# A change to a kernel

A Trainium2 kernel in raw Bass. Each change is traced through the code before it is run; then its result is given, and at the end why.

## The inputs

From the reference program:

~~~python
D_MODEL = 1024
BATCH = 1
SEQ = 512
DEPTH = 2
GRID_W = 64
CTX_LEN = 256
HEAD_DIM = 64
SCALE = HEAD_DIM ** -0.5
ROPE_HALF = HEAD_DIM // 2
ROPE_FREQS = HEAD_DIM // 4
ROPE_THETA = 10000.0
Q_BLOCK = 128
A_HEADS = 8
A_KV_HEADS = 2
B_HEADS = 8
B_KV_HEADS = 2
WINDOW = 128
C_HEADS = 8
NA_ROWS = 8
NA_COLS = 16
D_HEADS = 8
DECAY_LORA = 64
ICLR_LORA = 64
GATE_LORA = 128
GN_EPS = 64e-5
RMS_EPS = 1e-6
NEG_INF = -1e30
FFN_HIDDEN = -(-8 * D_MODEL // (3 * 256)) * 256
A_Q = A_HEADS * HEAD_DIM
A_KV = A_KV_HEADS * HEAD_DIM
B_Q = B_HEADS * HEAD_DIM
B_KV = B_KV_HEADS * HEAD_DIM
C_W = C_HEADS * HEAD_DIM
D_W = D_HEADS * HEAD_DIM
EVEN_WIDTHS = (A_Q, A_KV, A_KV, B_Q, B_KV, B_KV)
EVEN_IN = A_Q + 2 * A_KV + B_Q + 2 * B_KV
EVEN_MIX = A_Q + B_Q
D_SHIFT_W = 3 * D_W + DECAY_LORA + ICLR_LORA + GATE_LORA
ODD_IN = 3 * C_W + D_SHIFT_W
ODD_MIX = C_W + D_W
N_EVEN = (DEPTH + 1) // 2
N_ODD = DEPTH // 2
_first_inputs = first_inputs
_narrow_inputs = first_inputs
N_MOD = 6
def setup_inputs(seed=0):
    out = dict(first_inputs(seed))
    for name, value in second_inputs(seed + 1).items():
        if name != "x":
            out[name + "_2"] = value
    return out
def setup_inputs(seed=0):
    import zlib
    import numpy as np
    out = dict(_drawn_inputs(seed))
    spreads = {}
    factors = {'rpb_c': 3.354, 'ln_x_b': 2.758, 'norm_g_2': 3.632, 'ssd_conv_b_2': 7.589, 'ssd_d_2': 8.0}
    for name, (base, spread) in spreads.items():
        noise = np.random.default_rng([zlib.crc32(name.encode()), seed]).standard_normal(out[name].shape)
        drawn = base * np.exp(spread * noise) if base else spread * noise
        out[name] = jnp.asarray(drawn.astype(out[name].dtype))
    for name, factor in factors.items():
        out[name] = (out[name] * factor).astype(out[name].dtype)
    return out
~~~

## The kernel

This version passes the check below. Parts that the changes do not touch are left out, as marked.

~~~python
from contextlib import ExitStack, contextmanager
from dataclasses import dataclass
import numpy as np
import concourse.bass as bass
from concourse import mybir
F32 = mybir.dt.float32
F32R = mybir.dt.float32r
ALU = mybir.AluOpType
ACT = mybir.ActivationFunctionType
AX = mybir.AxisListType.X
P = 128
D = 1024
KD = D // P
CTX = 256
LAT = 512
TOK = CTX + LAT
FF = 2816
FT = FF // P
HD = 64
EPS = 1e-6
NEG = -1e30
# ... lines 22 to 24 left out
def stage(nc, *names):
    sems = [nc.alloc_semaphore(f"{n}_{nc.next_id()}") for n in names]
    with nc.Block() as block:
        yield (block, *sems)
    nc.clear_and_free_semaphores(sems)
    nc.all_engine_barrier()
def memory(nc, ctx):
    def sb(name, shape, dt=F32):
        return ctx.enter_context(nc.sbuf_tensor(f"{name}_{nc.next_id()}", shape, dt))
    def ps(name, shape):
        return ctx.enter_context(nc.psum_tensor(f"{name}_{nc.next_id()}", shape, F32))
# ... lines 36 to 95 left out
        return min(a for _, a, _, _ in self.streams)
    @property
    def lo(self):
        return min(t0 for _, _, t0, _ in self.streams)
# ... lines 100 to 143 left out
def stream(nc, xT, ones, lay, h, hidden, phases, norms, source=None, taps=None, mu=None):
# ... lines 145 to 149 left out
    W = TOK + (8 if conv else 4)
    Z0 = {0: 2, CTX: CTX + 6} if conv else {0: 1, CTX: CTX + 3}
    MARGIN = 4 if conv else 2
# ... lines 153 to 159 left out
    with ExitStack() as ctx:
        sb, ps = memory(nc, ctx)
# ... lines 162 to 165 left out
        square = [sb(f"square{j}", [P, TOK]) for j in range(2)]
        squares, rstd = sb("squares", [P, TOK]), sb("rstd", [P, TOK])
        eps = sb("eps", [P, 1])
# ... lines 169 to 179 left out
        with stage(nc, *names) as (block, *sems):
# ... lines 181 to 191 left out
            def _(sp):
                def load(p, i, s):
                    for j in range(2):
                        if not (p.g0 == 0 and is_step(i, 0)):
                            sp.wait_ge(S["w_ready"], 2 * i + (2 * p.g0 + j - 1))
                        sp.dma_start(staged[:, 0:p.KT, j * P:(j + 1) * P],
                                     p.w[:, :, bass.ds(i * p.stride + p.cols[j], P)]).then_inc(w_landed[j], 16)
                for p in phases:
                    steps_in(sp, p, lambda i, s: load(p, i, s))
# ... lines 201 to 342 left out
            def _(dve):
# ... lines 344 to 384 left out
                def finish(p, i, s):
# ... lines 386 to 417 left out
                    if USED[p.kind] == "in_used":
# ... lines 419 to 425 left out
                        for j in range(2):
                            if p.kind == "conv":
# ... lines 428 to 431 left out
                                tap, bias = taps
# ... lines 433 to 485 left out
            def _(pool):
# ... lines 487 to 496 left out
                def store(p, i, s):
                    for j in range(p.tiles):
                        rows = p.dram[bass.ds(i * (p.tiles * P) + (p.rows + j * P if p.kind == "store" else j * P), p.kept), :]
# ... lines 500 to 532 left out
def load_tokens(nc, xT, ident, parts):
    jobs = [(src, t, c0 + t) for src, c0 in parts for t in range(0, src.shape[0], P)]
    with ExitStack() as ctx:
        sb, ps = memory(nc, ctx)
        rows = [sb(f"rows{i}", [P, D]) for i in range(len(jobs))]
        turned = [ps(f"turned{i}", [P, 4, P]) for i in range(4)]
# ... lines 539 to 541 left out
            def _(sp):
                for i, (src, t, _) in enumerate(jobs):
                    sp.dma_start(rows[i][:], src[t:t + P, :]).then_inc(rows_ready, 16)
# ... lines 545 to 557 left out
            def _(dve):
                for i, (_, _, c) in enumerate(jobs):
                    for g in range(2):
                        n = 2 * i + g
                        dve.wait_ge(turned_ready, n + 1)
                        nc.vector.tensor_copy(xT[:, 4 * g:4 * g + 4, c:c + P], turned[n % 4][:]).then_inc(turned_used, 1)
def opening(nc, tables, ident, packs, conds, tokens, xT, w, b_cols, modT):
# ... lines 565 to 567 left out
    with ExitStack() as ctx:
        sb, ps = memory(nc, ctx)
# ... lines 570 to 572 left out
        turned = [ps(f"turned{i}", [P, 4, P]) for i in range(4)]
        small = [ps(f"small{i}", [P, P]) for i in range(2)]
        sums = ps("sums", [P, 2 * KD, 2])
# ... lines 576 to 578 left out
        with stage(nc, *names) as (block, *sems):
# ... lines 580 to 627 left out
            def _(act):
                act.wait_ge(S["cleared"], len(conds))
                act.wait_ge(S["vec_used"], 1)
                for i, cond in enumerate(conds):
                    for b in range(2):
                        op = nc.scalar.activation(cond[:, :, b], packs[0][0][:, KD * (2 * i + b):KD * (2 * i + b + 1)], ACT.Silu)
                    op.then_inc(S["cond_ready"], 1)
            @block.gpsimd
            def _(pool):
                for cond in conds:
                    nc.gpsimd.memset(cond[:], 0.0).then_inc(S["cleared"], 1)
                for v in range(1, len(packs)):
                    for r, n, src in packs[v][1]:
                        pool.dma_start(vectors[v][r:r + n, :], src).then_inc(S[f"vec_loaded{v}"], 16)
                for dst, src in tables[1:]:
                    pool.dma_start(dst[:], src).then_inc(S["tables_loaded"], 16)
            @block.vector
            def _(dve):
# ... lines 646 to 650 left out
                for s in range(n_mod):
# ... lines 652 to 654 left out
                    for i in AFTER[s]:
                        for g in range(2):
                            n, c = 2 * i + g, tokens[i][1]
                            dve.wait_ge(S["turned_ready"], n + 1)
                            nc.vector.tensor_copy(xT[:, 4 * g:4 * g + 4, c:c + P], turned[n % 4][:]).then_inc(S["turned_used"], 1)
                dve.wait_ge(S["summed"], 1)
# ... lines 661 to 663 left out
def modulation_columns(nc, ident, jobs):
    with ExitStack() as ctx:
        sb, ps = memory(nc, ctx)
        rows = [sb(f"rows{i}", [P, P]) for i in range(len(jobs))]
        turned = [ps(f"turned{i}", [P, P]) for i in range(len(jobs))]
        with stage(nc, "rows_loaded", "turned_ready") as (block, rows_loaded, turned_ready):
            @block.sync
            def _(sp):
                for i, (src, _, _, n0) in enumerate(jobs):
                    n = 6 * KD - n0
                    for b in range(2):
                        sp.dma_start(rows[i][b * n:(b + 1) * n, :], src[b, n0 * P:6 * D].rearrange("(n p) -> n p", p=P)
                                     ).then_inc(rows_loaded, 16)
            @block.tensor
            def _(pe):
                pe.wait_ge(rows_loaded, 32 * len(jobs))
                for i, (_, _, _, n0) in enumerate(jobs):
                    n = 2 * (6 * KD - n0)
                    nc.tensor.transpose(turned[i][:, 0:n], rows[i][0:n, :], ident[0:n, 0:n]).then_inc(turned_ready, 1)
            @block.vector
            def _(dve):
                for i, (_, b_cols, modT, n0) in enumerate(jobs):
                    n = 6 * KD - n0
                    dve.wait_ge(turned_ready, i + 1)
                    for b in range(2):
                        nc.vector.tensor_tensor(modT[:, n0:6 * KD, b], turned[i][:, b * n:(b + 1) * n], b_cols[:, n0:6 * KD], ALU.add)
def rms_scale(nc, xT, ones, gain):
    with ExitStack() as ctx:
        sb, ps = memory(nc, ctx)
        square = sb("square", [P, KD, LAT])
        rstd, std, eps = sb("rstd", [P, LAT]), sb("std", [P, LAT]), sb("eps", [P, 1])
        total = ps("total", [P, LAT])
        lat = slice(CTX, TOK)
        with stage(nc, "squared_even", "squared_odd", "eps_set", "summed", "std_ready", "rstd_ready") as (
                block, squared_even, squared_odd, eps_set, summed, std_ready, rstd_ready):
            @block.scalar
            def _(act):
                for k in range(0, KD, 2):
                    nc.scalar.activation(square[:, k, :], xT[:, k, lat], ACT.Square).then_inc(squared_even, 1)
                act.wait_ge(eps_set, 1)
                act.wait_ge(summed, 1)
                nc.scalar.activation(std[:], total[:], ACT.Sqrt, bias=eps[:, 0:1], scale=1.0 / D).then_inc(std_ready, 1)
            @block.tensor
            def _(pe):
                for k in range(KD):
                    pe.wait_ge(squared_odd if k % 2 else squared_even, k // 2 + 1)
                    mm = nc.tensor.matmul(total[:], ones[:], square[:, k, :], start=(k == 0), stop=(k == KD - 1))
                mm.then_inc(summed, 1)
            @block.vector
            def _(dve):
                nc.vector.memset(eps[:], EPS).then_inc(eps_set, 1)
                for k in range(1, KD, 2):
                    nc.vector.tensor_tensor(square[:, k, :], xT[:, k, lat], xT[:, k, lat], ALU.mult).then_inc(squared_odd, 1)
                dve.wait_ge(std_ready, 1)
                nc.vector.reciprocal(rstd[:], std[:]).then_inc(rstd_ready, 1)
                dve.wait_ge(rstd_ready, 1)
# ... lines 720 to 722 left out
def store_tokens(nc, xT, ident, out):
    with ExitStack() as ctx:
        sb, ps = memory(nc, ctx)
        rows = [sb(f"rows{i}", [P, D]) for i in range(LAT // P)]
        turned = [ps(f"turned{i}", [P, 4, P]) for i in range(4)]
        with stage(nc, "turned_ready", "turned_used", "stored") as (block, turned_ready, turned_used, stored):
            @block.tensor
            def _(pe):
                for n in range(2 * LAT // P):
                    if n >= 4:
                        pe.wait_ge(turned_used, n - 3)
                    c = CTX + n // 2 * P
                    for k in range(4):
                        tr = nc.tensor.transpose(turned[n % 4][:, k, :], xT[:, n % 2 * 4 + k, c:c + P], ident[:])
                    tr.then_inc(turned_ready, 1)
            @block.vector
            def _(dve):
                for n in range(2 * LAT // P):
                    dve.wait_ge(turned_ready, n + 1)
                    nc.vector.tensor_copy(rows[n // 2][:, n % 2 * 512:n % 2 * 512 + 512], turned[n % 4][:]
                                          ).then_inc(turned_used, 1)
            @block.sync
            def _(sp):
                for i in range(LAT // P):
# ... lines 747 to 844 stand in the diff
    q0: int
    pieces: tuple
    keys: tuple
    edges: tuple = ()
    biased: int = -1
    @property
    def width(self):
        return P * len(self.keys)
def whole_tile(i, biased=False):
# ... lines 854 to 866 left out
def attention(nc, ident, heads, qk, q_row, k_row, per_kv, v, v_row, mix, mix_row, tiles, edge=None, sinks=None, near=None, beside=None, tables=()):
# ... lines 868 to 874 left out
    with ExitStack() as ctx:
        sb, ps = memory(nc, ctx)
# ... lines 877 to 885 left out
        ntop, total, share = ([sb(f"{n}{s}", [P, 1]) for s in range(2)] for n in ("ntop", "total", "share"))
        bias = [sb(f"bias{s}", [P, 14, HD]) for s in range(2)] if near is not None else None
# ... lines 888 to 897 left out
        with stage(nc, "q_loaded0", "q_loaded1", "kv_loaded0", "kv_loaded1", "bias_loaded0", "bias_loaded1", "w_loaded0", "w_loaded1",
# ... lines 899 to 920 left out
            def _(sp):
                def load_kv(g):
# ... lines 923 to 928 left out
                    sp.dma_start(vT[s][:], v[v_row + g * HD:v_row + (g + 1) * HD, :]).then_inc(kv_loaded[s], 16)
                def load_q(h):
# ... lines 931 to 935 left out
                    if near is not None:
                        after(sp, adjusted, (h - 1) * per_head)
                        for r in range(2):
                            sp.dma_start(bias[s][HD * r:HD * r + HD, :, :], near[h, :, 1 - r:15 - r, :]).then_inc(bias_loaded[s], 16)
# ... lines 940 to 942 left out
                for h in range(heads):
                    if h == 0:
                        load_kv(0)
                        load_q(0)
                        for table, origin in tables:
                            sp.dma_start(table[:], origin).then_inc(tables_loaded, 16)
# ... lines 949 to 1041 left out
            def _(dve):
# ... lines 1043 to 1052 left out
                def top(n):
# ... lines 1054 to 1056 left out
                    if sinks is not None:
                        nc.vector.tensor_copy(b[:, t.width:t.width + 1], sinks[:, h:h + 1]).then_inc(adjusted, 1)
                    for c, side in t.edges:
                        nc.vector.tensor_tensor(b[:, c:c + P], b[:, c:c + P], edge[:, side, :], ALU.add).then_inc(adjusted, 1)
# ... lines 1061 to 1069 left out
                def scale(n):
                    p = n % 2
                    dve.wait_ge(exp_ready, n + 1)
                    nc.vector.reciprocal(share[p][:], total[p][:]).then_inc(share_ready, 1)
# ... lines 1074 to 1082 left out
                if tables:
                    dve.wait_ge(tables_loaded, 16 * len(tables))
# ... lines 1085 to 1100 left out
            def _(act):
                def cast_k(g):
# ... lines 1103 to 1105 left out
                    nc.scalar.copy(k_hi[s][:], k_raw[s][:]).then_inc(k_hi_ready, 1)
                def cast_q(h):
# ... lines 1108 to 1110 left out
                    nc.scalar.mul(q2[s][:, lo:TOK], q_raw[s][:, lo:TOK], HD ** -0.5).then_inc(q_hi, 1)
                def copy_v(g, part):
# ... lines 1113 to 1116 left out
                    nc.scalar.copy(vrow[g % 2][:, ks, :], aux[:, 0:(ks.stop - ks.start) * HD]).then_inc(v_ready, 1)
# ... lines 1118 to 1125 left out
                def copy_probs(n):
# ... lines 1127 to 1130 left out
                    into = ctx_T[s][:, :, t.q0:t.q0 + P] if t.q0 < CTX else None
# ... lines 1132 to 1137 left out
                    for c, k, m in runs:
                        dst = into if into is not None else lat_T[s][:, k:k + m, t.q0 - CTX:t.q0 - CTX + P]
                        op = nc.scalar.copy(dst, probsT_ps[:, c * P:(c + m) * P].rearrange("p (k q) -> p k q", q=P))
                    op.then_inc(probsT_copied, 1)
                def copy_out(h, m, t0, tn):
# ... lines 1143 to 1146 left out
                    nc.scalar.copy(outT[s][:, t0:t0 + tn], out_ps[0:HD, 0:tn]).then_inc(out_copied, 1)
                def finish(h, q):
                    if lat0 and q == 1:
                        copy_out(h, 0, 0, CTX)
                    if q == QT - (2 if lat0 else 1):
                        copy_out(h, 1 if lat0 else 0, CTX, LAT)
# ... lines 1153 to 1171 left out
            def _(pool):
# ... lines 1173 to 1177 left out
                def store_out(h):
                    pool.wait_ge(out_copied, (h + 1) * (2 if lat0 else 1))
                    pool.dma_start(mix[mix_row + h * HD:mix_row + (h + 1) * HD, lo:TOK], outT[h % 2][:, lo:TOK]).then_inc(stored[h % 2], 16)
                for h in range(heads):
                    if h:
                        if beside:
                            store_mod(h - 1)
                        store_out(h - 1)
                if beside:
                    store_mod(heads - 1)
                store_out(heads - 1)
                for s in range(2):
# ... lines 1190 to 1199 stand in the diff
RW = 512
CH = 64
NCH = TOK // CH
def rwkv_features(nc, mixed, w2, a2, g2, cols, block_ones, reset_table, arrays, dec, bonus, gate, beside):
    reset, reset_src = reset_table
    (kk_c, ka_c, rk_c, w0_c, a0_c) = cols
    TILES = RW // P
    RATE = float(np.exp(-0.5))
    UNITS = 4
    w_mod, cond, mod_rows, _ = beside
# ... lines 1210 to 1212 left out
    with ExitStack() as ctx:
        sb, ps = memory(nc, ctx)
# ... lines 1215 to 1227 left out
        parts = ((0, 512), (512, 256))
        with stage(nc, "lora_loaded", "lora_ready", "loaded0", "loaded1", "reset_loaded", "kk_in", "kk_squared", "kk_summed", "kk_root",
# ... lines 1230 to 1237 left out
            loaded, sums, exps, four = (loaded0, loaded1), (sums0, sums1), (exps0, exps1), (four0, four1)
# ... lines 1239 to 1246 left out
            def _(sp):
# ... lines 1248 to 1250 left out
                def load(m):
# ... lines 1252 to 1321 left out
            def _(act):
                def squares(m):
                    act.wait_ge(kk_in, m + 1)
                    after(act, kk_summed, m)
                    nc.scalar.activation(sq[:], kk[m % 2][:], ACT.Square).then_inc(kk_squared, 1)
                def root(m):
                    act.wait_ge(kk_summed, m + 1)
                    nc.scalar.activation(nrm[m % 2][:], Z[:, 0:TOK], ACT.Sqrt).then_inc(kk_root, 1)
# ... lines 1330 to 1416 left out
            def _(pool):
                def store(m, d):
                    pool.wait_ge(four[d], m + 1)
                    pool.wait_ge(exps[d], m + 1)
                    for n, t in enumerate((alpha[d], beta[d], kappa[d], rho[d])):
                        pool.dma_start(arrays[d, n, m * P:(m + 1) * P, :], t[:]).then_inc(stored[d], 16)
                    pool.dma_start(dec[d, m * P:(m + 1) * P, :], wc[d][:]).then_inc(stored[d], 16)
# ... lines 1424 to 1444 left out
def rwkv_chunks(nc, ident, masks_table, arrays, mixed, dec, ys):
# ... lines 1446 to 1449 left out
    with ExitStack() as ctx:
        sb, ps = memory(nc, ctx)
        slots = lambda n, shape: [[sb(f"{n}{s}{d}", shape) for d in range(2)] for s in range(2)]
        two = lambda n, shape: [sb(f"{n}{d}", shape) for d in range(2)]
        ar, be, ka = slots("ar", [P, H, 2, CH]), slots("be", [P, H, CH]), slots("ka", [P, H, CH])
# ... lines 1455 to 1469 left out
        with stage(nc, *names) as (block, *sems):
# ... lines 1471 to 1474 left out
            eye = masks[:, 0, 9, :]
# ... lines 1476 to 1496 left out
            def _(sp):
                def heads(t, cols):
                    return t.rearrange("(h k) t -> k h t", k=P)[:, :, cols]
                def load(i, s, latent):
# ... lines 1501 to 1773 left out
        sb, ps = memory(nc, ctx)
        y = [[sb(f"y{s}{n}", [P, LAT]) for n in range(4)] for s in range(2)]
        total, centred, square, std, out = ([sb(f"{n}{s}", [P, LAT]) for s in range(2)]
                                            for n in ("total", "centred", "square", "std", "out"))
        eps = sb("eps", [P, 1])
# ... lines 1779 to 1786 left out
            def _(sp):
                def load(i, s, first):
                    if not first:
                        sp.wait_ge(ready, i - 1)
                    for n, src in enumerate((ys[0], ys[1], bonus, gate)):
                        sp.dma_start(y[s][n][:], src[bass.ds(i * P, P), :]).then_inc(loaded[s], 16)
                steps_of(sp, TILES, load)
            @block.tensor
            def _(pe):
                def step(i, s, first):
                    pe.wait_ge(total_ready, i + 1)
                    nc.tensor.matmul(mean_ps[s][:], block_ones[:], total[s][:], start=True, stop=True).then_inc(mean_ready, 1)
                    pe.wait_ge(square_ready, i + 1)
                    nc.tensor.matmul(var_ps[s][:], block_ones[:], square[s][:], start=True, stop=True).then_inc(var_ready, 1)
                steps_of(pe, TILES, step)
            @block.scalar
            def _(act):
                act.wait_ge(eps_set, 1)
                def step(i, s, first):
                    act.wait_ge(centred_ready, i + 1)
                    nc.scalar.activation(square[s][:], centred[s][:], ACT.Square).then_inc(square_ready, 1)
                    act.wait_ge(var_ready, i + 1)
                    nc.scalar.activation(std[s][:], var_ps[s][:], ACT.Sqrt, bias=eps[:, 0:1], scale=1.0 / HD).then_inc(std_ready, 1)
                steps_of(act, TILES, step)
# ... lines 1811 to 1833 left out
            def _(pool):
                def store(i, s, first):
                    pool.wait_ge(ready, i + 1)
                    pool.dma_start(mix[bass.ds(i * P + row0, P), CTX:TOK], out[s][:]).then_inc(stored[s], 16)
                steps_of(pool, TILES, store)
                for s in range(2):
                    pool.wait_ge(stored[s], 16 * TILES // 2)
# ... lines 1841 to 1845 left out
    jobs = [(m, d) for m in range(2) for d in range(2)]
    with ExitStack() as ctx:
        sb, ps = memory(nc, ctx)
# ... lines 1849 to 1937 left out
            def _(pool):
                for i, (m, d) in enumerate(jobs):
                    pool.wait_ge(ready, i + 1)
                    for n in range(3):
                        pool.dma_start(arrays[d, n, m * P:(m + 1) * P, :], outs[n][:]).then_inc(stored, 16)
                    pool.dma_start(dec[d, m * P:(m + 1) * P, :], wc[:]).then_inc(stored, 16)
                pool.wait_ge(stored, 64 * len(jobs))
# ... lines 1945 to 1948 left out
        sb, ps = memory(nc, ctx)
# ... lines 1950 to 2076 left out
                def store(i, s, latent, first):
                    pool.wait_ge(o_c, 2 * i + 2)
                    for d in range(2):
                        pool.dma_start(ys[d].rearrange("(h v) t -> v h t", v=GV)[:, :, bass.ds(order(i, d, latent) * CH, CH)],
                                       o[s][d][:]).then_inc(stored[s], 16)
# ... lines 2082 to 2086 left out
        sb, ps = memory(nc, ctx)
        y0, y1, r, square, std, out = ([sb(f"{n}{s}", [P, TOK]) for s in range(2)] for n in ("y0", "y1", "r", "sq", "std", "out"))
        eps = sb("eps", [P, 1])
        total = [ps(f"total{s}", [P, 1024]) for s in range(2)]
# ... lines 2091 to 2096 left out
            def _(sp):
                def load(i, s, first):
                    if not first:
                        sp.wait_ge(ready, i - 1)
                    for dst, src in ((y0[s], ys[0][bass.ds(i * P, P), :]), (y1[s], ys[1][bass.ds(i * P, P), :]),
                                     (r[s], proj[bass.ds(i * P + AB_R, P), :])):
                        sp.dma_start(dst[:], src).then_inc(loaded[s], 16)
                steps_of(sp, GH, load)
            @block.tensor
            def _(pe):
                def step(i, s, first):
                    pe.wait_ge(squared, i + 1)
                    for t0, tn in ((0, 512), (512, 256)):
                        mm = nc.tensor.matmul(total[s][:, t0:t0 + tn], ones[:], square[s][:, t0:t0 + tn], start=True, stop=True)
                    mm.then_inc(summed, 1)
                steps_of(pe, GH, step)
# ... lines 2113 to 2140 left out
            def _(pool):
                def store(i, s, first):
                    pool.wait_ge(ready, i + 1)
                    pool.dma_start(mix[bass.ds(i * P, P), :], out[s][:]).then_inc(stored[s], 16)
                steps_of(pool, GH, store)
                for s in range(2):
                    pool.wait_ge(stored[s], 16 * GH // 2)
def gmlp(nc, ident, ones, proj, spatial_w, spatial_b, gain, mix):
    G = 4
    NT = TOK // P
    parts = ((0, 512), (512, 256))
    with ExitStack() as ctx:
        sb, ps = memory(nc, ctx)
        u, v = sb("u", [P, G, TOK]), sb("v", [P, G, TOK])
        square = sb("square", [P, G, TOK])
        mean, std, vt = sb("mean", [P, TOK]), sb("std", [P, TOK]), sb("vt", [P, NT, P])
        w, wt, bias = sb("w", [P, G, P]), sb("wt", [P, G, P]), sb("bias", [P, G, P])
        eps = sb("eps", [P, 1])
        sums = ps("sums", [P, 1024])
        turned = ps("turned", [P, 1024])
# ... lines 2161 to 2166 left out
            def _(sp):
                for dst, row in ((v, AB_G), (u, AB_U)):
                    sp.dma_start(dst[:], proj[row:row + G * P, :].rearrange("(g p) t -> p g t", p=P)).then_inc(loaded, 16)
                sp.dma_start(w[:], spatial_w.rearrange("g t s -> t g s")).then_inc(loaded, 16)
                sp.dma_start(bias[:], spatial_b.rearrange("(o g) t -> o g t", o=1).to_broadcast([P, G, P])).then_inc(loaded, 16)
# ... lines 2172 to 2246 left out
            def _(pool):
                pool.wait_ge(ready, G)
                pool.dma_start(mix[GVW:GVW + G * P, :].rearrange("(g p) t -> p g t", p=P), u[:]).then_inc(stored, 16)
                pool.wait_ge(stored, 16)
SI, SG, SH, SN = 2048, 4, 8, 128
GW = SI // SG
SC = 128
NSC = TOK // SC
SCC = CTX // SC
SSD_B, SSD_C, SSD_DT, SSD_Z = 2048, 2560, 3072, 3136
def ssd_steps(nc, ident, proj, dt_bias, a_log, reset_table, by_token, acum):
    reset, reset_src = reset_table
    R = 2 * SG * SH
    nac, eac, dtt, drt = by_token
    with ExitStack() as ctx:
        sb, ps = memory(nc, ctx)
        raw, mag, dt, da, c, e, rest = (sb(n, [R, TOK]) for n in ("raw", "mag", "dt", "da", "c", "e", "rest"))
        bias, a, one = sb("bias", [R, 1]), sb("a", [R, 1]), sb("one", [R, 1])
        turned = [ps(f"turned{n}", [P, NSC, R]) for n in range(3)]
# ... lines 2266 to 2315 left out
            def _(pe):
                pe.wait_ge(all_ready, 1)
                for n, src in enumerate((c, dt, rest)):
                    for k in range(NSC):
                        tr = nc.tensor.transpose(turned[n][:, k, :], src[:, k * SC:(k + 1) * SC], ident[0:R, 0:R])
                    tr.then_inc(turned_ready, 1)
def ssd_groups(nc, ident, mask_table, by_token, acum, xbc, skip_table, ys):
# ... lines 2323 to 2328 left out
    with ExitStack() as ctx:
        sb, ps = memory(nc, ctx)
# ... lines 2331 to 2342 left out
        with stage(nc, *names) as (block, *sems):
# ... lines 2344 to 2424 left out
            def _(act):
                def group(g, first):
# ... lines 2427 to 2444 left out
                    for w, (d, j, c) in enumerate(work):
                        s = w % 2
                        act.wait_ge(rows_loaded[s], g * (8 * NW) + 16 * (w // 2 + 1))
                        if j < NSC - 1:
                            if not (first and w < 2):
                                act.wait_ge(S["faded_c"], g * (NW - 2) + (w - 1))
                            edge = (SC - 1) * (1 - d)
                            nc.scalar.activation(last[d][:], rows[s][:, :, edge], ACT.Exp).then_inc(S["last_c"], 1)
                        if j >= SCC:
# ... lines 2454 to 2458 left out
                            for h in range(SH):
                                op = nc.scalar.activation(decay[d][:, h], shifted[d][:, h], ACT.Exp,
                                                          bias=nac[:, c, bass.ds(g * SH + (d * (SG * SH) + h), 1)])
# ... lines 2462 to 2465 left out
            def _(pool):
# ... lines 2467 to 2492 left out
                def store(g, m):
# ... lines 2494 to 2568 left out
def ssd_readout(nc, ident, ones, ys, proj, gain, out):
    T = GW // P
    with ExitStack() as ctx:
        sb, ps = memory(nc, ctx)
        y0, y1, z = ([sb(f"{n}{s}", [P, 4, 512]) for s in range(2)] for n in ("y0", "y1", "z"))
        scaled_rows = [sb(f"scaled_rows{s}", [P, T, LAT]) for s in range(2)]
        gated, square = sb("gated", [P, T, LAT]), sb("square", [P, T, LAT])
        std = [sb(f"std{s}", [P, LAT]) for s in range(2)]
        eps = sb("eps", [P, 1])
        turned = [ps(f"turned{t}", [P, LAT]) for t in range(T)]
        total = [ps(f"total{s}", [P, LAT]) for s in range(2)]
        def row_order(tile):
            return tile.rearrange("p (r c) -> p c r", c=64)
        with stage(nc, "eps_set", "loaded0", "loaded1", "sum_ready", "turned_ready", "silu_ready", "gated_ready", "squared",
# ... lines 2583 to 2636 left out
            def _(dve):
# ... lines 2638 to 2647 left out
                for g in range(SG):
# ... lines 2649 to 2660 left out
                    dve.wait_ge(std_ready, g + 1)
                    nc.vector.reciprocal(std[s][:], std[s][:]).then_inc(rstd_ready, 1)
                    dve.wait_ge(rstd_ready, g + 1)
                    dve.wait_ge(gated_ready, T * g + T)
                    if g >= 2:
                        dve.wait_ge(ready, g - 1)
# ... lines 2667 to 2679 left out
def build(nc, a, out):
    def dram(name, shape):
        return nc.dram_tensor(name, shape, F32, kind="Internal").ap()
    proj = dram("proj", (5184, TOK))
    mix = dram("mix", (D, TOK))
    rot = dram("rot", (1536, TOK))
# ... lines 2686 to 2695 left out
    with ExitStack() as ctx:
        sb, _ = memory(nc, ctx)
        xT = sb("xT", [P, KD, TOK])
        ident, ones, block_ones = sb("ident", [P, P]), sb("ones", [P, P]), sb("block_ones", [P, P])
# ... lines 2700 to 2711 left out
        norm_mix, norm_ffn, norm_out, norm_2, norm_out_2, qk_gains, mu = packed(
# ... lines 2713 to 2746 left out
        def stored(h, w, col0, ncols, lay, lat_only=False, **more):
# ... lines 2748 to 2770 left out
        def between(modT, gain, w_out, w_ffn, next_modT, next_gain, phases_of, by_column=False, **more):
            with ExitStack() as inner:
# ... lines 2773 to 2776 left out
                stream(nc, xT, ones, BOTH, h, hidden, phases + phases_of(h, 1),
                       [(modT, gain, SHIFT_FFN, SCALE_FFN, False), (next_modT, next_gain, SHIFT_MIX, SCALE_MIX, by_column)],
                       source=mix, **more)
        def last_of_block(modT, gain, w_out, w_ffn, final, hidden=None):
            with ExitStack() as inner:
                sb, _ = memory(nc, inner)
                h = Halves(sb, "h", [P, KD, ONLY_LAT.width])
                source = None if hidden else mix
                hidden = hidden or Halves(sb, "hidden", [P, KD, LAT])
                phases = out_phases(w_out, hidden, modT, ONLY_LAT, "x_ready" if source is not None else "")
                stream(nc, xT, ones, ONLY_LAT, h, hidden, phases + ffn_phases(h, hidden, *w_ffn, modT, ONLY_LAT),
                       [(modT, gain, SHIFT_FFN, SCALE_FFN, False)], source=source)
            rms_scale(nc, xT, ones, final)
# ... lines 2790 to 2798 stand in the diff
            attention(nc, ident, 8, proj, 0, 512, 1, proj, 1024, mix, 0, TILES_NEAR, near=a["neighbour_bias"], beside=products_of(second[0], 0))
            with ExitStack() as inner:
                sb, _ = memory(nc, inner)
                reset, masks = sb("reset", [P, TOK]), sb("masks", [P, 2, 10, CH])
                rwkv_features(nc, mixed, a["decay_w2"][0], a["iclr_a2"][0], a["gate_g2"][0], (kk, ka, rk, w0, a0), block_ones,
                              (reset, a["scan_reset"]), rwkv_arrays, rwkv_dec, bonus, gate, products_of(second[1], 0))
                rwkv_chunks(nc, ident, (masks, a["chunk_masks"]), rwkv_arrays, mixed, rwkv_dec, rwkv_ys)
                rwkv_readout(nc, rwkv_ys, block_ones, ln_w, ln_b, bonus, gate, mix, RW)
        def gla_layer():
            with ExitStack() as inner:
                sb, _ = memory(nc, inner)
                reset, masks = sb("reset", [P, TOK]), sb("masks", [P, 2, 10, CH])
                gla_features(nc, proj, a["ab_gate_w_2"][0], gate_b, (reset, a["scan_reset"]), gla_arrays, gla_dec)
                gla_chunks(nc, ident, (masks, a["chunk_masks"]), gla_arrays, proj, gla_dec, gla_ys)
                gla_readout(nc, gla_ys, ones, gla_gain, proj, mix)
# ... lines 2814 to 2823 left out
        cond, first = conditions(a["w_mod"], b_first, "first")
# ... lines 2825 to 2849 left out
def rope_tables():
# ... lines 2851 to 2853 left out
    cos, sin = np.ones((P, TOK), np.float32), np.zeros((P, TOK), np.float32)
# ... lines 2855 to 2858 left out
def window_edges():
    q, k = np.arange(P)[:, None], np.arange(P)[None]
    return np.ascontiguousarray(np.stack([np.where(k >= q, 0, NEG), np.where(k <= q, 0, NEG)], 1).astype(np.float32))
def neighbour_bias(rpb):
# ... lines 2863 to 2866 left out
    table = np.where(inside[None, None], rpb[:, :, column], np.asarray(NEG, rpb.dtype))
    return np.ascontiguousarray(table.transpose(0, 2, 1, 3))
def chunk_masks():
# ... lines 2870 to 2872 left out
        before, pos = (j < t, t) if d == 0 else (j > t, 63 - t)
# ... lines 2874 to 2878 left out
    return np.concatenate([out, out])
def scan_reset():
    m = np.ones((P, TOK), np.float32)
    m[:, ::64] = 0
    return m
def scan_reset_ssd():
    m = np.ones((P, TOK), np.float32)
    m[:, ::128] = 0
    return m
def ssd_mask():
    s, l = np.arange(128)[:, None], np.arange(128)[None]
    out = np.zeros((128, 2, 128), np.float32)
    out[:, 0], out[:, 1] = np.where(s <= l, 0, NEG), np.where(s >= l, 0, NEG)
    return out
def tables():
# ... lines 2894 to 2900 stand in the diff
    import concourse.bacc as bacc
    from concourse.bass_utils import run_bass_kernel_spmd
    arrays = {n: np.ascontiguousarray(v) for n, v in inputs.items()}
    rpb = arrays.pop("rpb_c")
    arrays["neighbour_bias"] = neighbour_bias(rpb[0])
    q, k = arrays.pop("q_norm_a")[0], arrays.pop("k_norm_a")[0]
    swap = lambda g: np.concatenate([g[32:], g[:32]])
    arrays["qk_gains"] = np.concatenate([g for turn in (lambda g: g, swap) for g in [turn(q)] * 8 + [turn(k)] * 2])
    arrays.update(tables())
    nc = bacc.Bacc("TRN2", target_bir_lowering=False, num_devices=1)
    aps = {n: nc.dram_tensor(f"in_{n}", v.shape, mybir.dt.from_np(v.dtype), kind="ExternalInput").ap()
# ... lines 2912 to 2916 left out
~~~

## The check

Each version is built for the chip and then run in the instruction-level simulator with its race detector on. The run must end, and the outputs must be finite and agree with the reference within bounds. A version can fail by a data race, a semaphore race, a deadlock, NaN or inf, wrong values, a read of memory that it has not written, or a refusal by the build. The simulator fills memory that was never written with NaN and refuses most reads of bytes that still belong to an earlier tile.

## Change 1, to the kernel above

~~~diff
--- before.py
+++ after.py
@@ -747,98 +747,141 @@
                     sp.wait_ge(turned_used, 2 * i + 2)
                     sp.dma_start(out[i * P:(i + 1) * P, :], rows[i][:]).then_inc(stored, 16)
                 sp.wait_ge(stored, 16 * LAT // P)
-def rope(nc, src, dst, row0, tiles, consts, gains=None, tables=()):
-    block_ones, cos, sin = consts
+def rope(nc, ident, src, dst, jobs, block_ones, swap_table, gains, cos_table, sin_table):
+    (swap, swap_src), (cos, cos_src), (sin, sin_src) = swap_table, cos_table, sin_table
+    SLOTS = 3
+    TT = TOK // P
+    normed = [n for n, (_, g) in enumerate(jobs) if g >= 0]
     with ExitStack() as ctx:
         sb, ps = memory(nc, ctx)
-        plain = [sb(f"plain{s}", [P, TOK]) for s in range(2)]
-        swapped = [sb(f"swapped{s}", [P, TOK]) for s in range(2)]
-        square = [sb(f"square{s}", [P, TOK]) for s in range(2)]
-        std = [sb(f"std{s}", [P, TOK]) for s in range(2)]
-        rstd = [sb(f"rstd{s}", [P, TOK]) for s in range(2)]
-        turned = [sb(f"turned{s}", [P, TOK]) for s in range(2)]
-        other = [sb(f"other{s}", [P, TOK]) for s in range(2)]
+        plain, turned = ([sb(f"{n}{s}", [P, TOK]) for s in range(SLOTS)] for n in ("plain", "turned"))
+        other, square = sb("other", [P, TOK]), sb("square", [P, TOK])
+        std, rstd = sb("std", [P, TT, 2]), sb("rstd", [P, TT, 2])
+        spread = sb("spread", [P, TT, 2, HD])
         eps = sb("eps", [P, 1])
-        total = [ps(f"total{s}", [P, 1024]) for s in range(2)]
-        with stage(nc, "loaded0", "loaded1", "eps_set", "squared", "summed", "std_ready", "rstd_ready", "parts",
-                   "joined", "ready", "stored0", "stored1", "tables_loaded") as (
-                block, loaded0, loaded1, eps_set, squared, summed, std_ready, rstd_ready, parts, joined, ready,
-                stored0, stored1, tables_loaded):
-            loaded, stored = (loaded0, loaded1), (stored0, stored1)
+        swapped = [ps(f"swapped{s}", [P, 1024]) for s in range(2)]
+        scale = ps("scale", [P, 1024])
+        sums = ps("sums", [P, TT, 2])
+        names = ["tables_loaded"] + [f"loaded{s}" for s in range(SLOTS)] + [f"stored{s}" for s in range(SLOTS)] + [
+            "eps_set", "swap_ready", "parts", "joined", "squared", "summed", "std_ready", "rstd_ready", "spread_ready", "scale_ready", "ready"]
+        with stage(nc, *names) as (block, *sems):
+            S = dict(zip(names, sems))
+            loaded, stored = ([S[f"{n}{s}"] for s in range(SLOTS)] for n in ("loaded", "stored"))
+            def done_with(n):
+                return sum(1 for m in normed if m <= n)
             @block.sync
             def _(sp):
-                for table, origin in tables:
-                    sp.dma_start(table[:], origin).then_inc(tables_loaded, 16)
-                def load(i, s, first):
-                    if not first:
-                        sp.wait_ge(ready, i - 1)
-                    sp.dma_start(plain[s][:], src[bass.ds(i * P + row0, P), :]).then_inc(loaded[s], 16)
-                    for h in range(4):
-                        sp.dma_start(swapped[s][32 * h:32 * h + 32, :],
-                                     src[bass.ds(i * P + (row0 + 32 * (h ^ 1)), 32), :]).then_inc(loaded[s], 16)
-                steps_of(sp, tiles, load)
+                for n, (row, _) in enumerate(jobs):
+                    if n >= SLOTS:
+                        sp.wait_ge(S["parts"], 2 * (n - SLOTS) + 1)
+                        sp.wait_ge(S["swap_ready"], n - SLOTS + 1)
+                        if done_with(n - SLOTS):
+                            sp.wait_ge(S["squared"], done_with(n - SLOTS))
+                    sp.dma_start(plain[n % SLOTS][:], src[row:row + P, :]).then_inc(loaded[n % SLOTS], 16)
+                    if n == 0:
+                        for table, origin in ((swap, swap_src), (cos, cos_src), (sin, sin_src)):
+                            sp.dma_start(table[:], origin).then_inc(S["tables_loaded"], 16)
+            @block.tensor
+            def _(pe):
+                def swap_halves(n):
+                    pe.wait_ge(loaded[n % SLOTS], 16 * (n // SLOTS + 1))
+                    if n >= 2:
+                        pe.wait_ge(S["parts"], 2 * (n - 2) + 2)
+                    for t0, tn in ((0, 512), (512, 256)):
+                        mm = nc.tensor.matmul(swapped[n % 2][:, t0:t0 + tn], swap[:], plain[n % SLOTS][:, t0:t0 + tn], start=True, stop=True)
+                    mm.then_inc(S["swap_ready"], 1)
+                def sum_squares(i):
+                    pe.wait_ge(S["squared"], i + 1)
+                    if i:
+                        pe.wait_ge(S["std_ready"], i)
+                    for t in range(TT):
+                        mm = nc.tensor.matmul(sums[:, t, :], square[:, t * P:(t + 1) * P], block_ones[:].rearrange("p (h c) -> p c h", h=2)[:, 0, :],
+                                              start=True, stop=True)
+                    mm.then_inc(S["summed"], 1)
+                def widen(i):
+                    pe.wait_ge(S["spread_ready"], i + 1)
+                    if i:
+                        pe.wait_ge(S["ready"], i)
+                    for t in range(TT):
+                        mm = nc.tensor.matmul(scale[:, t * P:(t + 1) * P], spread[:, t, :, :].rearrange("p h c -> p (h c)"), ident[:],
+                                              start=True, stop=True)
+                    mm.then_inc(S["scale_ready"], 1)
+                pe.wait_ge(S["tables_loaded"], 48)
+                for n, (_, g) in enumerate(jobs):
+                    swap_halves(n)
+                    if g >= 0:
+                        sum_squares(normed.index(n))
+                    if n and jobs[n - 1][1] >= 0:
+                        widen(normed.index(n - 1))
+                if jobs[-1][1] >= 0:
+                    widen(len(normed) - 1)
+            @block.scalar
+            def _(act):
+                act.wait_ge(S["eps_set"], 1)
+                for i, n in enumerate(normed):
+                    act.wait_ge(loaded[n % SLOTS], 16 * (n // SLOTS + 1))
+                    if i:
+                        act.wait_ge(S["summed"], i)
+                    nc.scalar.activation(square[:], plain[n % SLOTS][:], ACT.Square).then_inc(S["squared"], 1)
+                    act.wait_ge(S["summed"], i + 1)
+                    if i:
+                        act.wait_ge(S["rstd_ready"], i)
+                    nc.scalar.activation(std[:], sums[:], ACT.Sqrt, bias=eps[:, 0:1], scale=1.0 / HD).then_inc(S["std_ready"], 1)
+                    act.wait_ge(S["rstd_ready"], i + 1)
+                    if i:
+                        act.wait_ge(S["scale_ready"], i)
+                    nc.scalar.copy(spread[:], rstd[:].rearrange("p t (h o) -> p t h o", o=1).to_broadcast([P, TT, 2, HD])
+                                   ).then_inc(S["spread_ready"], 1)
+            @block.vector
+            def _(dve):
+                def invert(n):
+                    i = normed.index(n)
+                    dve.wait_ge(S["std_ready"], i + 1)
+                    if i:
+                        dve.wait_ge(S["spread_ready"], i)
+                    nc.vector.reciprocal(rstd[:], std[:]).then_inc(S["rstd_ready"], 1)
+                def rotate(n):
+                    s, g = n % SLOTS, jobs[n][1]
+                    dve.wait_ge(loaded[s], 16 * (n // SLOTS + 1))
+                    if n >= SLOTS:
+                        dve.wait_ge(stored[s], 16 * (n // SLOTS))
+                    if n:
+                        dve.wait_ge(S["joined"], n)
+                    for j, (t, table, into) in enumerate(((plain[s][:], cos, turned[s]), (swapped[n % 2][:, 0:TOK], sin, other))):
+                        if j:
+                            dve.wait_ge(S["swap_ready"], n + 1)
+                        if g >= 0:
+                            op = nc.vector.scalar_tensor_tensor(out=into[:], in0=t, scalar=gains[:, g:g + 1, j], in1=table[:],
+                                                                op0=ALU.mult, op1=ALU.mult)
+                        else:
+                            op = nc.vector.tensor_tensor(into[:], t, table[:], ALU.mult)
+                        op.then_inc(S["parts"], 1)
+                    if g >= 0:
+                        invert(n)
+                    dve.wait_ge(S["parts"], 2 * n + 2)
+                    nc.vector.tensor_tensor(turned[s][:], turned[s][:], other[:], ALU.add).then_inc(S["joined"], 1)
+                def finish(n):
+                    if jobs[n][1] >= 0:
+                        dve.wait_ge(S["scale_ready"], normed.index(n) + 1)
+                        dve.wait_ge(S["joined"], n + 1)
+                        nc.vector.tensor_tensor(turned[n % SLOTS][:], turned[n % SLOTS][:], scale[:, 0:TOK], ALU.mult).then_inc(S["ready"], 1)
+                nc.vector.memset(eps[:], EPS).then_inc(S["eps_set"], 1)
+                dve.wait_ge(S["tables_loaded"], 48)
+                for n in range(len(jobs)):
+                    rotate(n)
+                    if n:
+                        finish(n - 1)
+                finish(len(jobs) - 1)
             @block.gpsimd
             def _(pool):
-                nc.gpsimd.memset(eps[:], EPS).then_inc(eps_set, 1)
-            @block.scalar
-            def _(act):
-                def norm(i, s, first):
-                    act.wait_ge(loaded[s], 80 if first else (i - s) * 40 + 80)
-                    if not first:
-                        act.wait_ge(summed, i - 1)
-                    nc.scalar.activation(square[s][:], plain[s][:], ACT.Square).then_inc(squared, 1)
-                    act.wait_ge(summed, i + 1)
-                    nc.scalar.activation(std[s][:], total[s][:, 0:TOK], ACT.Sqrt, bias=eps[:, 0:1], scale=1.0 / HD
-                                         ).then_inc(std_ready, 1)
-                if gains is not None:
-                    act.wait_ge(eps_set, 1)
-                    steps_of(act, tiles, norm)
-            @block.tensor
-            def _(pe):
-                def norm(i, s, first):
-                    pe.wait_ge(squared, i + 1)
-                    if not first:
-                        pe.wait_ge(std_ready, i - 1)
-                    for t0, tn in ((0, 512), (512, 256)):
-                        mm = nc.tensor.matmul(total[s][:, t0:t0 + tn], block_ones[:], square[s][:, t0:t0 + tn],
-                                              start=True, stop=True)
-                    mm.then_inc(summed, 1)
-                if gains is not None:
-                    steps_of(pe, tiles, norm)
-            @block.vector
-            def _(dve):
-                def rotate(i, s, first):
-                    dve.wait_ge(loaded[s], 80 if first else (i - s) * 40 + 80)
-                    if not first:
-                        dve.wait_ge(stored[s], (i - s) * 8)
-                    for n, (t, table, into) in enumerate(((plain[s], cos, turned[s]), (swapped[s], sin, other[s]))):
-                        if gains is not None:
-                            op = nc.vector.scalar_tensor_tensor(out=into[:], in0=t[:], scalar=gains[:, bass.ds(i, 1), n],
-                                                                in1=table[:], op0=ALU.mult, op1=ALU.mult)
-                        else:
-                            op = nc.vector.tensor_tensor(into[:], t[:], table[:], ALU.mult)
-                        op.then_inc(parts, 1)
-                    dve.wait_ge(parts, 2 * i + 2)
-                    op = nc.vector.tensor_tensor(turned[s][:], turned[s][:], other[s][:], ALU.add)
-                    if gains is not None:
-                        op.then_inc(joined, 1)
-                        dve.wait_ge(std_ready, i + 1)
-                        nc.vector.reciprocal(rstd[s][:], std[s][:]).then_inc(rstd_ready, 1)
-                        dve.wait_ge(joined, i + 1)
-                        dve.wait_ge(rstd_ready, i + 1)
-                        op = nc.vector.tensor_tensor(turned[s][:], turned[s][:], rstd[s][:], ALU.mult)
-                    op.then_inc(ready, 1)
-                if tables:
-                    dve.wait_ge(tables_loaded, 16 * len(tables))
-                steps_of(dve, tiles, rotate)
-            @block.gpsimd
-            def _(pool):
-                def store(i, s, first):
-                    pool.wait_ge(ready, i + 1)
-                    pool.dma_start(dst[bass.ds(i * P + row0, P), :], turned[s][:]).then_inc(stored[s], 16)
-                steps_of(pool, tiles, store)
-                for s in range(2):
-                    pool.wait_ge(stored[s], 16 * ((tiles + 1 - s) // 2))
+                for n, (row, g) in enumerate(jobs):
+                    if g >= 0:
+                        pool.wait_ge(S["ready"], normed.index(n) + 1)
+                    else:
+                        pool.wait_ge(S["joined"], n + 1)
+                    pool.dma_start(dst[row:row + P, :], turned[n % SLOTS][:]).then_inc(stored[n % SLOTS], 16)
+                for s in range(SLOTS):
+                    pool.wait_ge(stored[s], 16 * len(range(s, len(jobs), SLOTS)))
 MOD_GROUPS = 4
 @dataclass
 class QueryTile:
@@ -1190,10 +1233,8 @@
                     pool.wait_ge(stored[s], 8 * heads)
                     if beside:
                         pool.wait_ge(mod_stored[s], 8 * MOD_GROUPS * heads)
-def even_mixer(nc, ident, proj, rot, mix, block_ones, gains, cos, sin, edge, sinks, beside=(None, None)):
-    consts = (block_ones, cos[0], sin[0])
-    rope(nc, proj, rot, 0, 5, consts, gains, tables=(cos, sin))
-    rope(nc, proj, rot, 768, 5, consts)
+def even_mixer(nc, ident, proj, rot, mix, block_ones, swap, gains, cos, sin, edge, sinks, beside=(None, None)):
+    rope(nc, ident, proj, rot, [job for m in range(5) for job in ((m * P, m), (768 + m * P, -1))], block_ones, swap, gains, cos, sin)
     attention(nc, ident, 8, rot, 0, 512, 4, proj, 640, mix, 0, TILES_WHOLE, beside=beside[0])
     attention(nc, ident, 8, rot, 768, 1280, 4, proj, 1408, mix, 512, TILES_WINDOW, edge=edge[0], sinks=sinks[0], beside=beside[1],
               tables=(edge, sinks))
@@ -2790,9 +2831,9 @@
         def attention_layer():
             with ExitStack() as inner:
                 sb, _ = memory(nc, inner)
-                cos, sin = sb("cos", [P, TOK]), sb("sin", [P, TOK])
+                cos, sin, swap = sb("cos", [P, TOK]), sb("sin", [P, TOK]), sb("swap", [P, P])
                 edge, sinks = sb("edge", [P, 2, P]), sb("sinks", [P, 8])
-                even_mixer(nc, ident, proj, rot, mix, block_ones, qk_gains.rearrange("p (n t) -> p t n", n=2),
+                even_mixer(nc, ident, proj, rot, mix, block_ones, (swap, a["half_swap"]), qk_gains.rearrange("p (n t) -> p t n", n=2),
                            (cos, a["rope_cos"]), (sin, a["rope_sin"]), (edge, a["window_edges"]), (sinks, on_lanes(a["sink_b"][0], 8)),
                            beside=(products_of(first[0], 2 * KD), products_of(first[1], 0)))
         def rwkv_layer():
@@ -2894,7 +2935,7 @@
     cos, sin = rope_tables()
     return {"identity": np.eye(P, dtype=np.float32), "all_ones": np.ones((P, P), np.float32),
             "block_ones": np.kron(np.eye(2), np.ones((HD, HD))).astype(np.float32),
-            "rope_cos": cos, "rope_sin": sin, "window_edges": window_edges(),
+            "half_swap": np.eye(P, dtype=np.float32)[np.arange(P) ^ 32], "rope_cos": cos, "rope_sin": sin, "window_edges": window_edges(),
             "scan_reset": scan_reset(), "scan_reset_ssd": scan_reset_ssd(),
             "chunk_masks": chunk_masks(), "ssd_mask": ssd_mask()}
 def kernel(**inputs):
~~~

### Trace

1. Hunks in order.
 - `rope` is rewritten. It takes a list `jobs` with three slots of `plain`/`turned`, single `other`, `square`, `std`, `rstd`, `spread`, PSUM `swapped0/1`, `scale`, `sums`, and 18 semaphores.
 - `even_mixer` makes one call with ten jobs instead of two calls.
 - `attention_layer` allocates `swap` [P,P] and passes `a["half_swap"]`.
 - `tables()` adds `half_swap`.

2. Jobs. The list is (0,0),(768,-1),(128,1),(896,-1),...,(512,4),(1280,-1). Ten jobs, `normed` = [0,2,4,6,8]. Rows 0..639 and 768..1407 are those of the two former calls, so `attention` at 0, 512, 768 and 1280 reads rows that are still written. `rot` has 1536 rows, so the last row, 1407, is inside.

3. Space. PSUM: each `swapped` is 4096 bytes, or 2 banks, so the pair takes 4. `scale` takes 2 and `sums` is 48 bytes in a seventh. Placed in order, `sums` starts at 12288, a bank start, so it shares no bank with `scale`. SBUF: 8 tiles of 3 KiB plus `spread` at 3 KiB replace 14 tiles of 3 KiB. `swap` adds 512 bytes. The total shrinks.

4. Is the swap the same as the removed four DMAs? `np.eye(P)[np.arange(P) ^ 32]` has a one at (i, i^32) and is symmetric. `matmul(swapped, swap, plain)` gives swap.T @ plain, so row m holds plain row m^32. The old code copied block h^1 of 32 rows into block h, which is the same map. Widths are 512 and 256, each in one bank. `swap` is fp32 like `plain`. It is written by the DMA counted in `tables_loaded`, and PE waits for 48 = three DMAs. Closed.

5. Is the norm right in its transposed form? `sums[:, t, :]` takes lhsT `square[:, t*P:(t+1)*P]` (K=128 channels, M=128 tokens). Its rhs is `block_ones` viewed "p (h c) -> p c h" at c=0, which is columns 0 and 64: one for partitions 0-63 and one for 64-127. The result is [token, head] sum of squares over 64 channels. Six matmuls with `start=True` share a bank. The Trainium skill's PSUM page says `first_mm` clears bits and not data, and none of these accumulates later, so the earlier columns survive. ACT forms sqrt(sum/64 + eps), and DVE inverts it.

6. The copy back: `spread` [P,6,2,64] is `rstd` with a step-0 last dimension; both operands have three free dimensions. `widen` has lhsT `spread[:, t]` as [token, 128 channels] and rhs `ident`, so output[channel, token] = rstd[token, channel//64]. Pieces of 128 columns at t*128: t=0..3 in the first bank, 4..5 in the second; none straddles. `scale[:, 0:TOK]` is fully written, 6*128 = 768. The swap i^32 stays inside a head of 64, so multiplying after the sum by `rstd` is the old formula. `gains[:, g:g+1, j]` is [P,1] with g=m, as `bass.ds(i, 1)` was.

7. Operand rules. `scalar_tensor_tensor` and `tensor_tensor` take `swapped` in PSUM with `sin` in SBUF, and `finish` takes `turned` in SBUF with `scale` in PSUM: one PSUM tensor each. ACT reads `sums` in PSUM. Pool only issues DMAs from SBUF. TensorE writes only PSUM, in fp32. All start at partition 0. Legal.

8. Can a load overwrite a `plain` slot still being read? Readers are DVE (first part), PE (swap) and ACT (square). Load 3: `parts`>=1, `swap_ready`>=1, `squared`>=1. Load 4 (slot 1, job 1 not normed): `parts`>=3, `swap_ready`>=2, `squared`>=1. Load 5: `parts`>=5, `swap_ready`>=3, done_with(2)=2. Load 9: `parts`>=13, `swap_ready`>=7, done_with(6)=4. Each covers every reader of job n-3. Since those readers waited for the slot's earlier DMA, only one DMA is in flight on each `loaded[s]`; values 16, 32, 48, 64 are unambiguous.

9. PSUM reuse. `swapped[n%2]` for n=2 waits `parts`>=2, the second part of job 0; for n=9 it waits 16, job 7's second. `sums` for i waits `std_ready`>=i, ACT's previous read. `scale` for i waits `ready`>=i, the previous `finish`; `ready` is raised only by normed jobs, so the count matches. A concurrent write to the other `swapped` is in different banks. No conflict.

10. Single buffers. `square`: ACT waits `summed`>=i. `std`: ACT waits `rstd_ready`>=i. `rstd`: DVE waits `spread_ready`>=i. `spread`: ACT waits `scale_ready`>=i. `other`: DVE waits `joined`>=n before either part. `turned[s]`: for n>=3, waits `stored[s]`>=16*(n//3). Same-engine read-after-write: the add waits `parts`>=2n+2, with `invert` merely between; `finish` waits `joined`>=n+1. `eps` is set by DVE and ACT waits `eps_set`.

11. Does the coupled order deadlock? First trips: PE does swap0, then sum0 after ACT's square. ACT makes std 1. DVE has done two parts, inverts, and raises joined=1. ACT spreads. PE does swap1, then widen0 (`spread_ready`>=1). DVE rotate(1) needs `swap_ready`>=2, then finish(0) gives ready=1. Pool stores 0, then 1 (`joined`>=2).
 Job 2: PE swap2 needs `parts`>=2 and sum1 needs `squared`=2, which ACT issues after spread 0. DVE invert(1) needs std 2 and spread 1, both reachable without DVE's later work.
 Job 3: swap3 needs `parts`>=4, rotate(3) needs `stored0`>=16 from finish(0), already done. PE widen(1) needs spread 2, whose `scale_ready`>=1 is met, and `ready`>=1. Then finish(2).

12. Middle and last. Rotate(5) needs store 2, whose `ready`=2 comes from finish(2), issued after rotate(3). Rotate(6) needs store 3, `joined`>=4, and Pool's earlier entries in its queue are jobs 0..2. Job 8: swap8 needs `parts`>=14, invert(4) needs `spread_ready`>=4, and ACT's fourth spread needs `scale_ready`>=3 from widen(2) in trip 5. Trip 9: PE swap9 then widen(4); `jobs[-1][1]` is -1, so no extra widen. DVE ends with rotate(9), finish(8), and an empty finish(9). Pool 8 waits `ready`>=5, which is reached; Pool 9 waits `joined`>=10. No cycle.

13. Ends and counts. Final `stored` waits: 4, 3 and 3 DMAs, so 64, 48, 48. All stores are complete before the stage clears its semaphores. Removed block: the old tables wait is now 48 for DVE and PE. ACT reads no table. `ident` and `block_ones` come from code outside the diff, and their loading lines are partly left out; the old rope read `block_ones` on PE at this point too, and `ident` feeds earlier transposes in `opening`.

14. Precision: swap and widen are fp32 matmuls by 0/1 matrices with finite inputs, so each output is one value plus zeros. No bf16 or float32r enters.

15. Weighing. No fault was found. The riskiest new access is the rewrite of the single `spread`/`scale` pair while a previous job is still in use. It is closed by `act.wait_ge(S["scale_ready"], i)` and `pe.wait_ge(S["ready"], i)`. Residual doubt lies in how the builder takes the zero-step broadcast. The forecast is a pass.

Verdict before the run: it passes the check (chance of passing: 90 in 100).

### Result

The version passed the check. It also gave the right result on a Trainium2 chip.

## Why change 1 passed

A near version failed with a semaphore race:

~~~text
SemaphoreRace: Pool (I-1835) waits for semaphore $117 ready_1495 >= 9, which can be met by DVE (I-1814) (incremented it to 9) and also by DVE (I-1815) (incremented it to 10): on hardware the wait may pass after either.
~~~

From that version to this one:

~~~diff
--- before.py
+++ after.py
@@ -802,5 +802,5 @@
                     pe.wait_ge(S["spread_ready"], i + 1)
                     if i:
-                        pe.wait_ge(S["ready"], normed[i - 1] + 1)
+                        pe.wait_ge(S["ready"], i)
                     for t in range(TT):
                         mm = nc.tensor.matmul(scale[:, t * P:(t + 1) * P], spread[:, t, :, :].rearrange("p h c -> p (h c)"), ident[:],
@@ -860,8 +860,5 @@
                         invert(n)
                     dve.wait_ge(S["parts"], 2 * n + 2)
-                    op = nc.vector.tensor_tensor(turned[s][:], turned[s][:], other[:], ALU.add)
-                    op.then_inc(S["joined"], 1)
-                    if g < 0:
-                        dve.wait_ge(S["joined"], n + 1)
+                    nc.vector.tensor_tensor(turned[s][:], turned[s][:], other[:], ALU.add).then_inc(S["joined"], 1)
                 def finish(n):
                     if jobs[n][1] >= 0:
@@ -869,6 +866,4 @@
                         dve.wait_ge(S["joined"], n + 1)
                         nc.vector.tensor_tensor(turned[n % SLOTS][:], turned[n % SLOTS][:], scale[:, 0:TOK], ALU.mult).then_inc(S["ready"], 1)
-                    else:
-                        dve.sem_inc(S["ready"], 1)
                 nc.vector.memset(eps[:], EPS).then_inc(S["eps_set"], 1)
                 dve.wait_ge(S["tables_loaded"], 48)
@@ -880,6 +875,9 @@
             @block.gpsimd
             def _(pool):
-                for n, (row, _) in enumerate(jobs):
-                    pool.wait_ge(S["ready"], n + 1)
+                for n, (row, g) in enumerate(jobs):
+                    if g >= 0:
+                        pool.wait_ge(S["ready"], normed.index(n) + 1)
+                    else:
+                        pool.wait_ge(S["joined"], n + 1)
                     pool.dma_start(dst[row:row + P, :], turned[n % SLOTS][:]).then_inc(stored[n % SLOTS], 16)
                 for s in range(SLOTS):
~~~

The easiest place to break was the hand-over of `turned` to Pool. Only normed jobs get a last multiply, so the passing version gives Pool a different signal for each kind. The passing version waits `S["ready"], normed.index(n) + 1` for normed jobs and `S["joined"], n + 1` for the rest. Each increment rides on the `tensor_tensor` that writes the tile. `ready` therefore rises five times, always from a multiply.

The near version made one `ready` count of ten by adding `dve.sem_inc(S["ready"], 1)` for plain jobs. At the end DVE runs `finish(8)` and `finish(9)` with no wait between them. The other pairs of finishes have a `rotate` with its waits in between. The wait of the near `rotate(9)` on `joined` stands before `finish(8)`, so it does not cover that multiply. I-1814 is likely the multiply of job 8 and I-1815 the bare increment of job 9.

The deciding rule is the message's: the wait for 9 can be met by either. The Trainium skill's PSUM page gives the mechanism: a sequencer instruction waits only for dispatch of earlier engine work. Pool could then store job 8 before its multiply has landed; on a chip that is not run.

With `ready` raised by normed jobs only, the wait of `widen` became `S["ready"], i`.

The trace in hindsight. The forecast was right. Steps 9, 11 and 12 carried it: `ready` is raised only by normed jobs, Pool's last waits are `ready`>=5 and `joined`>=10, and the order has no cycle. The trace did not ask whether two increments could meet one Pool wait, which is where the near version failed, and it named the `spread`/`scale` pair as the riskiest place instead. Step 13's statement about how `ident` and `block_ones` are loaded rested on left-out lines. The result settles that point for this run, and also step 15's doubt about the zero-step broadcast, which the build took and which gave the right values in the simulator and on the chip.

To carry over. When some jobs skip their last engine instruction, check that their completion signal still rides on the instruction that wrote the tile or on a later engine instruction of that engine, or follows a wait or an explicit drain that covers that write, and that, where a wait counts an engine increment but not a bare increment of the same semaphore that follows it, the bare one is ordered after the engine increment or after that wait, the last trip included.
